# A change to a kernel

A Trainium2 kernel in raw Bass. Each change is traced through the code before it is run; then its result is given, and at the end why.

## The inputs

From the reference program:

~~~python
D_MODEL = 1024
BATCH = 1
SEQ = 1024
DEPTH = 1
DEC_BATCH = 8
DEC_SEQ = 4
PAST_LEN = 512
PAGE_SIZE = 128
N_META = 16
MIX_WIDTH = D_MODEL
POOL_WIDTH = MIX_WIDTH // 2
POOL_WINDOWS = (2, 4, 8, 16)
POOL_GROUP = POOL_WIDTH // len(POOL_WINDOWS)
POOL_HIST = max(POOL_WINDOWS) - 1
ATTN_WIDTH = MIX_WIDTH - POOL_WIDTH
HEAD_DIM = 64
N_HEADS = ATTN_WIDTH // HEAD_DIM
SB_BLOCK = 128
SB_BIAS_HI = -2.0
SB_BIAS_LO = -9.0
N_GROUPS = 4
EXPERTS_PER_GROUP = 8
N_EXPERTS = N_GROUPS * EXPERTS_PER_GROUP
TOP_K = 2
D_EXPERT = D_MODEL // 2
MOE_BLOCK = 64
EPS = 1e-6
kernel_name = 'hymba_pool_stickbreak_hmoe_step'
_drawn_inputs = setup_inputs
def setup_inputs(seed: int = 0) -> dict:
    key = jax.random.key(seed)
    ks = jax.random.split(key, 24)
    f32 = jnp.float32
    n_pages = PAST_LEN // PAGE_SIZE
    n_used = DEC_BATCH * n_pages
    n_phys = n_used + n_used // 4
    nrm = lambda k, shape, s: jax.random.normal(k, shape, f32) * s
    page_table = jax.random.permutation(ks[5], n_phys)[:n_used].reshape(DEC_BATCH, n_pages).astype(jnp.int32)
    sb_bias = jnp.broadcast_to(jnp.linspace(SB_BIAS_HI, SB_BIAS_LO, N_HEADS, dtype=f32), (DEPTH, N_HEADS)) + nrm(ks[20], (DEPTH, N_HEADS), 0.05)
    return {
        'x_prompt': nrm(ks[0], (BATCH, SEQ, D_MODEL), 1.0),
        'x_sample': nrm(ks[1], (DEC_BATCH, DEC_SEQ, D_MODEL), 1.0),
        'cache_k': nrm(ks[2], (DEPTH, n_phys, PAGE_SIZE, N_HEADS, HEAD_DIM), 1.0),
        'cache_v': nrm(ks[3], (DEPTH, n_phys, PAGE_SIZE, N_HEADS, HEAD_DIM), 1.0),
        'state_pool': nrm(ks[4], (DEPTH, DEC_BATCH, POOL_HIST, POOL_WIDTH), 1.0),
        'page_table': page_table,
        'meta_tokens': nrm(ks[6], (N_META, D_MODEL), 1.0),
        'norm_mix': 1.0 + nrm(ks[7], (DEPTH, D_MODEL), 0.02),
        'w_in': nrm(ks[8], (DEPTH, D_MODEL, POOL_WIDTH + 3 * ATTN_WIDTH), D_MODEL ** -0.5),
        'g_q': 1.0 + nrm(ks[9], (DEPTH, HEAD_DIM), 0.02),
        'g_k': 1.0 + nrm(ks[10], (DEPTH, HEAD_DIM), 0.02),
        'sb_bias': sb_bias,
        'w_pool': nrm(ks[11], (DEPTH, len(POOL_WINDOWS), POOL_GROUP, POOL_GROUP), POOL_GROUP ** -0.5),
        'pool_scale': 1.0 + nrm(ks[12], (DEPTH, POOL_WIDTH), 0.02),
        'w_out': nrm(ks[13], (DEPTH, MIX_WIDTH, D_MODEL), MIX_WIDTH ** -0.5),
        'norm_ffn': 1.0 + nrm(ks[14], (DEPTH, D_MODEL), 0.02),
        'w_group': nrm(ks[15], (DEPTH, D_MODEL, N_GROUPS), D_MODEL ** -0.5),
        'w_expert': nrm(ks[16], (DEPTH, D_MODEL, N_EXPERTS), D_MODEL ** -0.5),
        'w_gate': nrm(ks[17], (DEPTH, N_EXPERTS, D_MODEL, D_EXPERT), D_MODEL ** -0.5),
        'w_up': nrm(ks[18], (DEPTH, N_EXPERTS, D_MODEL, D_EXPERT), D_MODEL ** -0.5),
        'w_down': nrm(ks[19], (DEPTH, N_EXPERTS, D_EXPERT, D_MODEL), D_EXPERT ** -0.5),
    }
def setup_inputs(seed=0):
    import zlib
    import numpy as np
    out = dict(_drawn_inputs(seed))
    spreads = {}
    factors = {'g_q': 23.775, 'pool_scale': 2.938, 'norm_ffn': 3.341}
    for name, (base, spread) in spreads.items():
        noise = np.random.default_rng([zlib.crc32(name.encode()), seed]).standard_normal(out[name].shape)
        drawn = base * np.exp(spread * noise) if base else spread * noise
        out[name] = __import__('jax').numpy.asarray(drawn.astype(out[name].dtype))
    for name, factor in factors.items():
        out[name] = (out[name] * factor).astype(out[name].dtype)
    return out
~~~

## The kernel

This version passes the check below. Parts that the changes do not touch are left out, as marked.

~~~python
import math
import concourse.bass as bass
from concourse import mybir
F32 = mybir.dt.float32
F32R = mybir.dt.float32r
I32 = mybir.dt.int32
U32 = mybir.dt.uint32
ACT = mybir.ActivationFunctionType
ALU = mybir.AluOpType
AXX = mybir.AxisListType.X
P = 128
D = 1024
KT = D // P
SEQ, META = 1024, 16
TP = SEQ + META
DB, DS = 8, 4
TS = DB * DS
T = TP + TS
NT = -(-T // P)
ROWS = [min(P, T - P * t) for t in range(NT)]
LAST = NT - 1
TAILP = TP - P * LAST
H, HD = 8, 64
HP = H // 2
PW = 512
AW = H * HD
# ... lines 27 to 29 left out
PAST, PAGE = 512, 128
NPG = PAST // PAGE
EPS = 1e-6
CG = 256
NK = TP
SQ = 2
TAIL_Q = 32
NKS = PAST + ROWS[-1]
PIECES = [(0, 512), (512, 512), (1024, T - 1024)]
NE, NGRP, EPG = 32, 4, 8
F = D // 2
FT = F // P
CAP = 96
OVB = 2 * T // CAP
NBLK = NE + OVB
NCOL = NBLK + 3
# ... lines 46 to 50 left out
def row0(t):
    return P * t
class Chain:
    def __init__(self, eng, sem):
        self.eng, self.sem, self.n = eng, sem, 0
# ... lines 56 to 64 left out
def hybrid_step(nc, x_prompt, x_sample, cache_k, cache_v, state_pool, page_table, meta_tokens,
# ... lines 66 to 70 left out
    def place(name, shape, dtype, at):
        size = 4
        for n in shape[1:]:
            size *= n
        size = -(-size // 32) * 32
        assert base <= at and at + size <= end, (name, at, size, end)
        return nc.alloc_sbuf_tensor_at(name, shape, dtype, offset=at), at + size
    at_x = base
    xh, at = place("xh", [P, KT, T], F32R, at_x)
    xl, at_w = place("xl", [P, KT, T], F32R, at)
    w_raw, w_hi, w_lo = [], [], []
    at = at_w
    for i in range(2):
        for lst, nm, dt in ((w_raw, "w_raw", F32), (w_hi, "w_hi", F32R), (w_lo, "w_lo", F32R)):
            tns, at = place(f"{nm}{i}", [P, KT, CG], dt, at)
            lst.append(tns)
    at_q = at
    qT, at = place("qT", [P, HP, T], F32, at_q)
    kT, at = place("kT", [P, HP, T], F32, at)
    junk, _ = place("junk", [P, D], F32, at)
    vv, at_m = place("vv", [P, NT, AW], F32, at)
    xt = []
    at = at_m
    for i in range(3):
        tns, at = place(f"xt{i}", [P, D], F32, at)
        xt.append(tns)
    gmix, at = place("gmix", [P, D], F32, at)
    NKN = 3
    sq, kn = [], []
    for i in range(2):
        tns, at = place(f"sq{i}", [P, CG], F32, at)
        sq.append(tns)
    for i in range(NKN):
        tns, at = place(f"kn{i}", [P, CG], F32, at)
        kn.append(tns)
    ss, at = place("ss", [P, 2], F32, at)
    rs, at = place("rs", [P, 2], F32, at)
    hs, at = place("hs", [P, 2, 4], F32, at)
    hr, at = place("hr", [P, 2, 4], F32, at)
    at_c = at
    wp_sb, at = place("wp_sb", [P, NG, P], F32, at_c)
    hist, at = place("hist", [P, PW], F32, at)
    up_rows, at = place("up_rows", [TAILP, PW], F32, at)
    us_rows, at = place("us_rows", [TS, PW], F32, at)
    ident, at = place("ident", [P, P], F32, at)
    gq_bc, at = place("gq_bc", [P, HD], F32, at)
    gk_bc, at = place("gk_bc", [P, HD], F32, at)
    bias_bc, at = place("bias_bc", [P, H], F32, at)
    bias_tail, at = place("bias_tail", [P, 2], F32, at)
    bias_smp, at = place("bias_smp", [P, 1], F32, at)
    diag_mask, at = place("diag_mask", [P, P], F32, at)
    tail_mask, at = place("tail_mask", [P, TAILP], F32, at)
    smp_mask, at = place("smp_mask", [P, DB // SQ, ROWS[-1]], F32, at)
    pscale, at = place("pscale", [P, NG], F32, at)
    rcnt, at = place("rcnt", [P, 16], F32, at)
    pint, at = place("pint", [P, 4], I32, at)
    pflt, at = place("pflt", [P, 8], F32, at)
    col48, at = place("col48", [P, ROWS[-1]], F32, at)
    us_cols, at = place("us_cols", [P, NG, TS], F32, at)
    pt_sb, at = place("pt_sb", [1, DB * NPG], I32, at)
    at_u = at
    u_ext, at = place("u_ext", [P, NG, 16 + TP], F32, at_m)
    es, at = place("es", [P, NG, DB, 20], F32, at)
    d_tail, at = place("d_tail", [P, NG, ROWS[-1]], F32, at)
    wsmall = []
    for i in range(2):
        tns, at = place(f"wsmall{i}", [P, DB, 20], F32, at)
        wsmall.append(tns)
    assert at <= at_c
    wsum, at = [], at_u
    for i in range(2):
        tns, at = place(f"wsum{i}", [P, 16 + TP], F32, at)
        wsum.append(tns)
    sg, am, pb, aT = [], [], [], []
    pgv0, at = place("pgv0", [PAGE, NPG, AW], F32, at_w)
    for i in range(2):
        for lst, nm, shape in ((sg, "sg", [P, NK]), (am, "am", [P, NK]), (pb, "pb", [P, NK + 1]),
                               (aT, "aT", [P, NT, P])):
            tns, at = place(f"{nm}{i}", shape, F32, at)
            lst.append(tns)
    o_sb, at = place("o_sb", [P, AW], F32, at)
    assert at <= at_q, (at, at_q)
    pgk = []
    at = at_m
# ... lines 155 to 161 stand in the diff
    w_r, at = place("w_r", [P, KT, NGRP + NE], F32, at_u + 4 * D)
    lg, at = place("lg", [P, NT, NGRP + NE], F32, at)
    xmid, at_e = place("xmid", [P, NT, D], F32, at_q)
    def weights(nm, dtype, places):
        shapes = ([P, KT, F], [P, KT, F], [P, FT, D])
        return [place(f"{nm}{j}", shapes[j], dtype, at)[0] for j, at in enumerate(places)]
    size = 4 * KT * F
    e_raw = weights("e_raw", F32, [at_x, at_x + size, at_x + 2 * size])
    e_hi = weights("e_hi", F32R, [at_w, at_w + 2 * size, at_q])
    e_lo = weights("e_lo", F32R, [at_w + size, at_e, at_q + size])
    at_r = at_x + 3 * size
    assert at_w + 3 * size <= at_q and at_q + 2 * size <= at_e
# ... lines 174 to 180 stand in the diff
    assert at <= at_c, (at, at_c)
    at = at_c
    for i in range(2):
        tns, at = place(f"yo{i}", [CAP, D], F32, at)
        yo.append(tns)
    zrow, _ = place("zrow", [CAP, D], F32, at_c)
    row_oh, _ = place("row_oh", [P, NT, 2, CAP], F32, at_u)
    hT_hi, at = place("hT_hi", [P, FT, CAP], F32R, at_u)
    hT_lo, at = place("hT_lo", [P, FT, CAP], F32R, at)
    sgl, at = place("sgl", [CAP, F], F32, at)
    hid, at = place("hid", [CAP, F], F32, at)
    gffn, at = place("gffn", [P, D], F32, at_u)
# ... lines 193 to 200 stand in the diff
                          ("gw", [P, NT], F32), ("le", [P, NT, EPG], F32), ("tmp8", [P, NT, EPG], F32),
                          ("oh", [P, 2, NT, EPG], F32), ("mx", [P, 2, NT], F32), ("gt", [P, 2, NT], F32),
                          ("ek", [P, 2, NT, NE], F32), ("eb", [P, NT, NE], F32), ("cum", [P, NT, NE], F32),
                          ("key", [P, 2, NT], F32), ("keyi", [P, 2, NT], I32),
                          ("fieldi", [P, 3, 2, NT], I32), ("field", [P, 3, 2, NT], F32), ("kcol", [P, NE], F32), ("bk", [P, 2, NT], F32), ("rw", [P, 2, NT], F32), ("cl", [P, 2, NT], F32),
# ... lines 206 to 214 left out
    past, at = place("past", [1, OVB, NE], F32, small_at["ek"])
    assert at <= small_at["cum"]
    (gmx, goh, gex, gw, le, tmp8, oh, mx, gt, ek, eb, cum, key, keyi, fieldi, field, kcol, bk, rw, cl, cnt, nov, ovend, ovst,
     tab, tabf, vld, gtab, valid, tok, io4, io8, io128, io_one, jt, prow, nprow, before, ones, cmp_, ovm, ovmi, rsum) = small.values()
# ... lines 219 to 228 left out
    def t_ps(n):
        return bank[:, 4 + n % 2, :].rearrange("p (c n) -> p c n", n=P)
    units = []
# ... lines 232 to 246 left out
    def groups(u):
        ch = chunks(u)
# ... lines 249 to 259 left out
    def key_group(b, hp):
        return first_of_keys[b // SQ] + (b % SQ) * HP + hp
# ... lines 262 to 286 left out
    def o_ps(i):
        return bank[:, 6 + out_bank[outs[i]], :]
    def tile_of(i):
        return outs[i][1] if outs[i][0] == "tile" else None
    def out_rows(i):
        return 32 * SQ if tile_of(i) is None else P if tile_of(i) < LAST else TAILP
# ... lines 293 to 335 left out
    s_t = sem("banks_transposed")
    s_te = sem("banks_copied")
    s_av = sem("values_summed")
    s_os = sem("o_copied")
# ... lines 340 to 343 left out
    s_kld = [sem(f"k_page_loaded{i}") for i in range(2)]
    s_vld = [sem(f"v_page_loaded{i}") for i in range(2)]
    s_kTs = sem("past_k_copied")
# ... lines 347 to 359 left out
    s_lgp = sem("logits_product")
# ... lines 361 to 372 left out
    s_eh = [sem(f"{nm}_hi_ready") for nm in ("gate", "up", "down")]
    s_el = [sem(f"{nm}_lo_ready") for nm in ("gate", "up", "down")]
# ... lines 375 to 377 left out
    s_gl = [sem(f"gathered{i}") for i in range(2)]
# ... lines 379 to 392 left out
    s_dve = sem("dve_chain")
# ... lines 394 to 404 left out
    assert all(steps[s][0] in "qk" for s in range(NQK))
# ... lines 406 to 438 left out
    def since(eng, sem, value):
        if not (type(value) is int and value <= 0):
            eng.wait_ge(sem, value)
    def blocks(eng, first, body, last, further):
# ... lines 443 to 445 left out
        with eng.Fori(1, NE // 2 - 1) as i:
            for k in range(2):
                body(k, 2 * i + k)
        for b in range(NE - 2, NE):
# ... lines 450 to 459 stand in the diff
        def _(sp):
            def load_x(t):
# ... lines 462 to 469 left out
                else:
                    sp.dma_start(xt[t % 3][0:TAILP, :], x_prompt[0, lo:SEQ, :]).then_inc(s_xld[t % 3], 16)
                    sp.dma_start(xt[t % 3][TAILP:TAILP + TS, :],
                                 x_sample.rearrange("b s d -> (b s) d")).then_inc(s_xld[t % 3], 16)
            def load_w(n):
                kind, half = order[n]
# ... lines 476 to 481 left out
            sp.dma_start(gmix[:, :], norm_mix.to_broadcast([P, D])).then_inc(s_const, 16)
# ... lines 483 to 487 left out
            sp.dma_start(gq_bc[:, :], g_q.to_broadcast([P, HD])).then_inc(s_gain, 16)
            sp.dma_start(gk_bc[:, :], g_k.to_broadcast([P, HD])).then_inc(s_gain, 16)
            for s in range(NQK):
                kind, half, t = steps[s]
# ... lines 492 to 499 left out
                if s == 2 * NT:
                    sp.dma_start(hist[0:DB * HIST, :], state_pool.rearrange("b h w -> (b h) w")).then_inc(s_hld, 16)
# ... lines 502 to 516 left out
            sp.dma_start(pool_p, up_rows[TAILP - HIST:TAILP, :]).then_inc(s_ust, 16)
            sp.dma_start(u_scr, us_rows[:, :]).then_inc(s_uscr, 16)
            sp.dma_start(pool_s[:, 0:HIST - DS, :], state_pool[:, DS:HIST, :]).then_inc(s_ust, 16)
            sp.wait_ge(s_uscr, 16)
            sp.dma_start(pool_s[:, HIST - DS:HIST, :],
                         u_scr.rearrange("(b s) w -> b s w", s=DS)).then_inc(s_ust, 16)
            for s in range(NQK, NS):
                _, half, t = steps[s]
                r = ROWS[t]
                sp.wait_ge(s_v, s - NQK + 1)
                sp.dma_start(v_all[row0(t):row0(t) + r, half * CG:half * CG + CG],
                             vv[0:r, t, half * CG:half * CG + CG]).then_inc(s_vst, 16)
# ... lines 529 to 540 left out
            for g in range(NSG):
                for b in range(SQ * g, SQ * g + SQ):
                    if b >= 2:
                        sp.wait_ge(s_t, key_group(b - 2, HP - 1) + 1)
                    load_pages(cache_k, pgk[b % 2], s_kld[b % 2], b)
                for b in range(SQ * g, SQ * g + SQ):
                    if b >= 2:
                        sp.wait_ge(s_av, smp_summed(b - 2))
                    load_pages(cache_v, pgv[b % 2], s_vld[b % 2], b)
            def load_w_out(n):
                if n >= 2:
                    sp.wait_ge(s_whi, 8 + n - 1)
                    sp.wait_ge(s_wlo, 8 + n - 1)
# ... lines 554 to 560 stand in the diff
            sp.wait_ge(s_av, summed_at(NU - 1))
            load_w_out(1)
            for t in range(NT):
# ... lines 564 to 569 left out
                else:
                    sp.dma_start(xmid[0:TAILP, t, :], x_prompt[0, lo:SEQ, :]).then_inc(s_xr[t], 16)
# ... lines 572 to 575 left out
            def load_part(j, e, b):
                since(sp, s_el[j], 2 * b)
                part = (gate_v, up_v, down_v)[j][bass.ds(e, 1)].rearrange("a p k f -> (a p) k f")
                sp.dma_start(e_raw[j][:, :, :], part).then_inc(s_wl[j], 16)
            sp.wait_ge(s_zr, 1)
            sp.dma_start(n_scr[T:NY, :], zrow[:, :]).then_inc(s_yst, 16)
            sp.dma_start(y_all[T:NY, :], zrow[:, :]).then_inc(s_yst, 16)
            for t in range(NT):
                r = ROWS[t]
                sp.wait_ge(s_n2, t + 1)
# ... lines 586 to 596 stand in the diff
            load_part(1, 2, 2)
            with sp.Fori(3, NE) as b:
                load_part(0, b, b)
                load_part(2, b - 1, b - 1)
                load_part(1, b, b)
# ... lines 602 to 610 stand in the diff
                            load_part(j, e, o + NE)
            for i in range(NKN):
                sp.wait_ge(s_kst[i], 16 * len([s for s in range(2 * NT) if s % NKN == i]))
            sp.wait_ge(s_vst, 16 * 2 * NT)
        @block.gpsimd
        def _(pool):
# ... lines 617 to 637 left out
                pool.wait_ge(s_kst[i], 16 * len([s for s in range(2 * NT) if s % NKN == i]))
            chain.link(pool.memset(u_ext[:, :, 0:16], 0.0))
            pool.memset(es[:, :, :, 0:1], 0.0).then_inc(s_pad, 1)
# ... lines 641 to 647 stand in the diff
            pool.memset(lg[:, LAST, :], 0.0).then_inc(s_zr, 1)
            pool.wait_ge(s_zr, 1)
# ... lines 650 to 654 left out
            for out, pattern, first, mult in ((tok[:, :], [[P, NT]], -T, 1), (io4[:, :], [[1, NGRP]], -NGRP, 0),
                                              (io8[:, :], [[1, EPG]], -EPG, 0), (io128[:, :], [[1, P]], 0, 0), (io_one[:, :], [[1, P]], 1, 0),
                                              (jt[:, :], [[CAP, OVMAX]], CAP, 0), (nprow[:, :], [[0, 1]], 0, -1)):
                chain.link(pool.iota(out, pattern, base=first, channel_multiplier=mult,
# ... lines 659 to 664 stand in the diff
                if b >= 2:
                    pool.wait_ge(s_xt, b - 1)
                pool.indirect_dma_start(out=xg[i][0:CAP, :], out_offset=None, in_=n_scr,
                                        in_offset=bass.IndirectOffsetOnAxis(ap=gidx[i][:, 0:1].bitcast(U32), axis=0)
                                        ).then_inc(s_gl[i], 16)
            def block_io(b):
                gather(b + 3)
                pool.wait_ge(s_ya, b + 1)
                pool.wait_ge(s_yd, b + 1)
                pool.wait_ge(s_sx2, b + 1)
                pool.indirect_dma_start(out=y_all,
                                        out_offset=bass.IndirectOffsetOnAxis(ap=sidx[b % 2][:, 0:1].bitcast(U32), axis=0),
                                        in_=yo[b % 2][:, :], in_offset=None, compute_op=ALU.add,
                                        bounds_check=NY - 1).then_inc(s_sc, 16)
                pool.wait_ge(s_gl[(b + 3) % 2], 16 * ((b + 3) // 2 + 1))
                pool.wait_ge(s_sc, 16 * (b + 1))
# ... lines 681 to 684 left out
                gather(b)
            for b in range(NE):
# ... lines 687 to 695 stand in the diff
            def square(t):
                r = ROWS[t]
# ... lines 698 to 704 left out
            def norm_stages(i):
# ... lines 706 to 713 left out
                if 1 <= i <= NT:
                    t, r = i - 1, ROWS[i - 1]
                    act.wait_ge(s_xT, t + 1)
                    act.activation(xh[:, :, row0(t):row0(t) + r], xT_ps[:, :, 0:r], ACT.Copy).then_inc(s_xh, 1)
            def split_hi(n):
# ... lines 719 to 721 left out
                act.activation(w_hi[n % 2][:, :, :], w_raw[n % 2][:, :, :], ACT.Copy).then_inc(s_whi, 1)
# ... lines 723 to 726 left out
            for s in range(NQK + 3):
# ... lines 728 to 745 left out
                if 3 <= s < NQK + 3:
                    kind, half, t = steps[s - 3]
# ... lines 748 to 758 left out
            for i, (g, piece) in enumerate(usteps):
# ... lines 760 to 766 left out
                else:
                    act.activation(u_ext[:, g, 16 + lo:16 + TP], ps[:, 0:TAILP], ACT.Copy).then_inc(s_uc, 1)
                    act.activation(es[:, g, :, 16:20], ps[:, TAILP:TAILP + TS].rearrange("p (b j) -> p b j", j=DS),
                                   ACT.Copy).then_inc(s_uc, 1)
                    act.activation(us_cols[:, g, :], ps[:, TAILP:TAILP + TS], ACT.Copy).then_inc(s_uc, 1)
            act.wait_ge(s_ut, 1)
            act.activation(up_rows[:, :], bank[0:TAILP, 6, :], ACT.Copy).then_inc(s_ur, 1)
            act.activation(us_rows[:, :], bank[0:TS, 7, :], ACT.Copy).then_inc(s_ur, 1)
            split_hi(7)
            act.wait_ge(s_ssq, NT)
            for s in range(NQK, NS):
                _, half, t = steps[s]
                r = ROWS[t]
                act.wait_ge(s_pr, turn(s) + 1)
                act.activation(vv[0:r, t, half * CG:half * CG + CG], proj_ps(s)[0:r, :], ACT.Copy).then_inc(s_v, 1)
# ... lines 782 to 787 left out
            def sigmoid(u):
# ... lines 789 to 798 left out
                act.activation(sg[u % 2][:, NK - w:NK], z_ps(u)[:, 0:w], ACT.Sigmoid, bias=bias,
                               scale=HD ** -0.5).then_inc(s_sg, 1)
            def copy_banks(u):
                for j, group in enumerate(groups(u)):
                    n = first_group(u) + j
                    act.wait_ge(s_t, n + 1)
# ... lines 805 to 809 left out
                    if len(full) < len(group):
                        c, keys = group[-1]
                        last = act.activation(aT[u % 2][0:keys, c, :], t_ps(n)[0:keys, len(full), :], ACT.Copy)
                    last.then_inc(s_te, 1)
            def copy_o(u):
                i, ends = out_of(u)
                if ends:
# ... lines 817 to 823 stand in the diff
                if ends and t is not None:
                    r = out_rows(i)
                    act.wait_ge(s_oT, i + 1)
                    act.activation(xh[:, HP:KT, row0(t):row0(t) + r],
                                   o_ps(i).rearrange("p (c n) -> p c n", n=P)[:, :, 0:r], ACT.Copy).then_inc(s_oh, 1)
                if t is None:
                    act.wait_ge(s_oT, i + 1)
                    for half in range(2):
                        rows = slice(64 * half, 64 * half + 64)
# ... lines 833 to 836 left out
            def copy_keys(g):
                for b in range(SQ * g, SQ * g + SQ):
                    for hp in range(HP):
# ... lines 840 to 846 stand in the diff
                act.wait_ge(s_wld[n % 2], 16 * (4 + n // 2 + 1))
                if n < 2:
# ... lines 849 to 851 left out
                act.activation(w_hi[n % 2][:, :, :], w_raw[n % 2][:, :, :], ACT.Copy).then_inc(s_whi, 1)
# ... lines 853 to 868 left out
            for t in range(NT + 2):
# ... lines 870 to 880 left out
                if t >= 2:
                    i, r = t - 2, ROWS[t - 2]
                    act.wait_ge(s_n2T, i + 1)
                    if i >= 2:
                        act.wait_ge(s_lgp, i - 1)
                    act.activation(nT[i % 2][:, :, 0:r], norm_ps(i)[:, :, 0:r], ACT.Copy).then_inc(s_n2c, 1)
# ... lines 887 to 900 left out
            def weight_whole(j, b):
                for half in range(2):
                    weight_hi(j, b, half)
# ... lines 904 to 954 left out
        def _(dve):
# ... lines 956 to 980 left out
            def norm_heads(s):
                kind, half, t = steps[s]
# ... lines 983 to 1037 left out
            for h in range(H):
                rows = slice(32 * (h % 4), 32 * (h % 4) + 32)
# ... lines 1040 to 1043 left out
            def diff(g):
# ... lines 1045 to 1069 left out
                dve.tensor_tensor(u[:, 0:w - 1], sums[:, 0:w - 1], u[:, 0:w - 1], ALU.subtract).then_inc(s_d, 1)
                dve.wait_ge(s_d, g + 1)
            def pool_lo(g):
                for piece in range(3):
# ... lines 1074 to 1076 left out
                    dve.scalar_tensor_tensor(out=xl[:, g, lo:lo + n], in0=wide_ps(NS + NUS + i)[:, 0:n],
                                             scalar=pscale[:, g:g + 1], in1=xh[:, g, lo:lo + n].bitcast(F32),
                                             op0=ALU.mult, op1=ALU.subtract).then_inc(s_pl, 1)
# ... lines 1080 to 1083 left out
            for g in range(NG):
                pool_lo(g)
            dve.wait_ge(s_pad, 2)
# ... lines 1087 to 1093 stand in the diff
            last.then_inc(s_qz, 1)
            def weigh(u):
                kind, w = units[u][0], width(u)
# ... lines 1097 to 1109 left out
                if u >= 2:
                    dve.wait_ge(s_t, first_group(u - 2) + len(groups(u - 2)))
                dve.tensor_tensor(am[u % 2][:, lo:NK], row[:, lo:NK], prod[:, lo + 1:NK + 1], ALU.mult).then_inc(s_am, 1)
                dve.wait_ge(s_am, u + 1)
            def lo_o(u):
                i, ends = out_of(u)
                t = tile_of(i)
                if ends and t is not None:
                    r = P if t < LAST else TAILP
                    dve.wait_ge(s_oh, i + 1)
                    dve.tensor_tensor(xl[:, HP:KT, row0(t):row0(t) + r],
                                      o_ps(i).rearrange("p (c n) -> p c n", n=P)[:, :, 0:r],
                                      xh[:, HP:KT, row0(t):row0(t) + r].bitcast(F32), ALU.subtract).then_inc(s_ol, 1)
                if t is None:
                    dve.wait_ge(s_oh, i + 1)
                    dve.wait_ge(s_act, outs[i][1] + 1)
                    for half in range(2):
                        rows = slice(64 * half, 64 * half + 64)
# ... lines 1128 to 1134 left out
            def split_out_lo(n):
# ... lines 1136 to 1138 left out
                dve.tensor_tensor(w_lo[n % 2][:, :, :], w_raw[n % 2][:, :, :], w_hi[n % 2][:, :, :].bitcast(F32),
                                  ALU.subtract).then_inc(s_wlo, 1)
# ... lines 1141 to 1192 left out
            def weight_lo(j, b, half):
                h = e_raw[j].shape[1] // 2
                k = slice(h * half, h * half + h)
                dve.wait_ge(s_eh[j], 2 * b + half + 1)
                dve.tensor_tensor(e_lo[j][:, k, :], e_raw[j][:, k, :], e_hi[j][:, k, :].bitcast(F32),
                                  ALU.subtract).then_inc(s_el[j], 1)
            def weight_whole(j, b):
                for half in range(2):
                    weight_lo(j, b, half)
            first_best(goh[:, :, :], gmx[:, :], lg[:, :, 0:NGRP], io4, NGRP)
            dve.tensor_tensor(gex[:, :, :], lg[:, :, 0:NGRP], wide(gmx[:, :], NGRP), ALU.subtract).then_inc(s_gx, 1)
# ... lines 1204 to 1212 left out
            dve.tensor_tensor(gt[:, 1, :], mx[:, 1, :], mx[:, 0, :], ALU.subtract).then_inc(s_gx, 1)
# ... lines 1214 to 1223 left out
            chain.link(dve.reciprocal(gw[:, :], gw[:, :]))
            chain.link(dve.tensor_scalar(gt[:, 0, :], gt[:, 1, :], 1.0, None, ALU.add))
# ... lines 1226 to 1232 stand in the diff
            for t in range(1, NT):
                chain.link(dve.tensor_tensor(cum[:, t, :], totals[:, t - 1, :], cum[:, t - 1, :], ALU.add))
            chain.link(dve.tensor_tensor(cnt[:, :], totals[:, LAST, :], cum[:, LAST, :], ALU.add))
            chain.link(dve.tensor_tensor(cum[:, :, :], bank[:, 6, 0:NT * NE].rearrange("p (t e) -> p t e", t=NT),
# ... lines 1237 to 1273 left out
            for k in range(2):
                chain.done(dve.tensor_tensor(row_oh[:, :, k, :], over(io_one[:, 0:CAP], NT), wide(rw[:, k, :], CAP), ALU.is_equal))
                chain.link(dve.tensor_tensor(col_oh[:, :, k, 0:NCOL], over(io128[:, 0:NCOL], NT), wide(cl[:, k, :], NCOL),
                                             ALU.is_equal))
                chain.link(dve.tensor_tensor(col_oh[:, :, k, NCOL:2 * NCOL], col_oh[:, :, k, 0:NCOL], wide(gt[:, k, :], NCOL),
# ... lines 1279 to 1285 stand in the diff
            chain.link(dve.scalar_tensor_tensor(out=tabf[:, :], in0=vld[:, :], scalar=nprow[0:CAP, :], in1=tabf[:, :],
                                                op0=ALU.mult, op1=ALU.add))
            chain.link(dve.tensor_copy(gtab[:, :], bank[0:CAP, 5, NCOL:2 * NCOL]))
# ... lines 1289 to 1291 left out
            def name_gather(b, i):
                dve.wait_ge(s_gl[i], 16 * (b // 2) if type(b) is int else 8 * (b - i))
# ... lines 1294 to 1300 left out
            def block_lo(b, i):
                dve.wait_ge(s_xe, b + 1)
                dve.tensor_tensor(xel[i][:, :, :], xT_ps[:, :, 0:CAP], xeh[i][:, :, :].bitcast(F32),
                                  ALU.subtract).then_inc(s_xc, 1)
# ... lines 1305 to 1309 left out
            def hidden_lo(b):
                dve.wait_ge(s_hh, b + 1)
                dve.tensor_tensor(hT_lo[:, :, :], hT_ps, hT_hi[:, :, :].bitcast(F32), ALU.subtract).then_inc(s_hl, 1)
            def right_half(b, i):
                dve.wait_ge(s_dp, 2 * b + 2)
# ... lines 1315 to 1324 stand in the diff
                chain.link(dve.tensor_tensor(past[:, :, :], ends_, blocks_, ALU.is_le))
# ... lines 1326 to 1332 stand in the diff
                hidden_lo(b)
                name_gather(b + 3, 1 - i)
                name_scatter(b, i)
                weight_whole(1, b + 1)
                if not (type(b) is int and b == NE - 2):
# ... lines 1338 to 1362 left out
        def _(pe):
# ... lines 1364 to 1381 left out
            def project(s):
                kind, half, t = steps[s]
# ... lines 1384 to 1420 left out
            for i, (g, piece) in enumerate(usteps):
# ... lines 1422 to 1424 left out
                lo, cols = PIECES[piece]
# ... lines 1426 to 1444 left out
            for i, (g, piece) in enumerate(usteps):
                lo, cols = PIECES[piece]
# ... lines 1447 to 1452 left out
                pe.matmul(wide_ps(NS + NUS + i)[:, 0:cols], wp_sb[:, g, :], d, start=True, stop=True).then_inc(s_pm, 1)
            def scores(u):
# ... lines 1455 to 1458 left out
                if u >= 2:
                    pe.wait_ge(s_sg, u if kind == "tail" else u - 1)
                z = z_ps(u)
                if kind == "full":
                    _, t, h = units[u]
                    rows = slice(64 * (h % 2), 64 * (h % 2) + 64)
# ... lines 1465 to 1468 left out
                elif kind == "tail":
                    for j in range(4):
                        h = 4 * units[u][1] + j
                        rows = slice(64 * (h % 2), 64 * (h % 2) + 64)
                        for lo in range(0, w, 512):
                            n = min(512, w - lo)
                            last = pe.matmul(z[32 * j:32 * j + 32, lo:lo + n],
                                             qT[rows, h // 2, row0(LAST):row0(LAST) + TAIL_Q],
                                             kT[rows, h // 2, lo:lo + n], start=True, stop=True)
                else:
                    g = units[u][1]
                    if g == 0:
# ... lines 1481 to 1505 stand in the diff
                for j, group in enumerate(groups(u)):
                    n = first_group(u) + j
                    if n >= 2:
                        pe.wait_ge(s_te, n - 1)
# ... lines 1510 to 1512 left out
                    last.then_inc(s_t, 1)
            def sum_values(u):
                kind = units[u][0]
                i, _ = out_of(u)
                pe.wait_ge(s_te, first_group(u) + len(groups(u)))
                if freed_by[outs[i]] is not None and (kind == "smp" or units[u][-1] == 0):
                    pe.wait_ge(s_ol, outs.index(freed_by[outs[i]]) + 1)
                ch = chunks(u)
                if kind == "full":
                    h = units[u][2]
                    for c, keys in ch:
                        last = pe.matmul(o_ps(i)[:, h * HD:(h + 1) * HD], aT[u % 2][0:keys, c, :],
# ... lines 1525 to 1546 stand in the diff
                if ends:
                    r, step = out_rows(i), P if tile_of(i) is not None else P - 2 * DS
                    pe.wait_ge(s_os, i + 1)
                    for c in range(HP):
# ... lines 1551 to 1699 left out
    for name, shape in _OUTS.items():
# ... lines 1701 to 1708 left out
~~~

## The check

Each version is built for the chip and then run in the instruction-level simulator with its race detector on. The run must end, and the outputs must be finite and agree with the reference within bounds. A version can fail by a data race, a semaphore race, a deadlock, NaN or inf, wrong values, a read of memory that it has not written, or a refusal by the build. The simulator fills memory that was never written with NaN and refuses most reads of bytes that still belong to an earlier tile. The race detector takes semaphore waits and drains, with what follows from them, as order. Queue order serves between TensorE's matmuls and transposes, except in the row-tile case below; on another engine it does not order a compute instruction's write after an earlier compute instruction's read, whatever the distance. It also counts as data races, when nothing orders them, two engines on one PSUM bank and 32-partition quadrant, reads included; two matmuls from different row tiles of one tiling mode into one bank and quadrant; and two Pool instructions in which different Q7 cores both read or both write the same 16 partitions, the cores being counted from each operand's start partition. A wait on an engine's compute instruction covers its earlier compute instructions. Most reads of SBUF or PSUM bytes last written under another tensor's name are refused, padding included.

## Change 1, to the kernel above

~~~diff
--- before.py
+++ after.py
@@ -155,7 +155,7 @@
     for i in range(2):
         tns, at = place(f"pgk{i}", [PAGE, NPG, AW], F32, at)
         pgk.append(tns)
-    qz, at = place("qz", [P, DB, HP, 32], F32, at)
+    qz, at = place("qz", [P, HP, DB, 32], F32, at)
     assert at <= at_c
     pgv = [pgv0, place("pgv1", [PAGE, NPG, AW], F32, at_c)[0]]
     kTs, at_end = place("kTs", [P, HP, PAST], F32, at_u)
@@ -174,7 +174,11 @@
     xg, xeh, xel, yo, gidx, sidx, gcol = [], [], [], [], [], [], []
     at = at_e + size
     for i in range(2):
-        for lst, nm, shape, dt in ((xg, "xg", [P, D], F32), (xeh, "xeh", [P, KT, CAP], F32R), (xel, "xel", [P, KT, CAP], F32R),
+        tns, at = place(f"xg{i}", [P, D], F32, at)
+        xg.append(tns)
+    at_x2 = at
+    for i in range(2):
+        for lst, nm, shape, dt in ((xeh, "xeh", [P, KT, CAP], F32R), (xel, "xel", [P, KT, CAP], F32R),
                                    (gidx, "gidx", [CAP, 1], I32), (sidx, "sidx", [CAP, 1], I32), (gcol, "gcol", [CAP, 1], F32)):
             tns, at = place(f"{nm}{i}", shape, dt, at)
             lst.append(tns)
@@ -193,8 +197,8 @@
     nT = [place(f"nT{i}", [P, KT, P], F32, at_e + 4 * D * i)[0] for i in range(2)]
     junk2, at = place("junk2", [P, D], F32, at_e + 8 * D)
     assert at <= at_e + size
-    col_oh, at = place("col_oh", [P, NT, 2, 2 * NCOL], F32, at_e)
-    assert at <= at_e + size
+    col_oh, at = place("col_oh", [P, NT, 2, 2 * NCOL], F32, at_x2)
+    assert at <= at_x2 + 16 * KT * CAP
     small, small_at = {}, {}
     at = at_r
     for nm, shape, dt in (("gmx", [P, NT], F32), ("goh", [P, NT, NGRP], F32), ("gex", [P, NT, NGRP], F32),
@@ -450,10 +454,11 @@
             last(b)
         eng.wait_ge(s_tab, 1)
         n_over = eng.value_load(ovmi[0:1, OVB:OVB + 1], min_val=0, max_val=OVB)
-        with eng.Fori(0, OVB // 2) as i:
-            for k in range(2):
-                with eng.If(n_over > 2 * i + k):
-                    further(k, 2 * i + k + NE)
+        with eng.If(n_over > 0):
+            with eng.Fori(0, OVB // 2) as i:
+                for k in range(2):
+                    with eng.If(n_over > 2 * i + k):
+                        further(k, 2 * i + k + NE)
     blk = nc.Block()
     with nc.allow_non_contiguous_dma(reason="small vectors and broadcasts"), blk as block:
         @block.sync
@@ -554,7 +559,7 @@
                 sp.dma_start(w_raw[n % 2][:, :, :], w_out_v[:, :, n * CG:n * CG + CG]).then_inc(s_wld[n % 2], 16)
             sp.wait_ge(s_av, smp_summed(DB - 1))
             load_w_out(0)
-            sp.wait_ge(s_kTs, DB)
+            sp.wait_ge(s_kTs, DB * HP)
             sp.dma_start(gffn[:, :], norm_ffn.to_broadcast([P, D])).then_inc(s_wr, 16)
             sp.dma_start(w_r[:, :, 0:NGRP], w_group.rearrange("(kt p) e -> p kt e", p=P)).then_inc(s_wr, 16)
             sp.dma_start(w_r[:, :, NGRP:NGRP + NE], w_expert.rearrange("(kt p) e -> p kt e", p=P)).then_inc(s_wr, 16)
@@ -586,11 +591,13 @@
                 sp.dma_start(n_scr[row0(t):row0(t) + r, :], xg[t % 2][0:r, :]).then_inc(s_nst[t % 2], 16)
             sp.wait_ge(s_wo, len(wsteps))
             load_part(0, 0, 0)
+            load_part(1, 0, 0)
             for t in range(NT):
                 sp.dma_start(y_all[row0(t):row0(t) + ROWS[t], :], xmid[0:ROWS[t], t, :]).then_inc(s_yst, 16)
-            load_part(1, 0, 0)
             load_part(2, 0, 0)
             load_part(0, 1, 1)
+            for i in range(2):
+                sp.wait_ge(s_gl[i], 16)
             load_part(1, 1, 1)
             load_part(2, 1, 1)
             load_part(0, 2, 2)
@@ -602,9 +609,8 @@
             load_part(2, NE - 1, NE - 1)
             sp.wait_ge(s_tab, 1)
             n_over = sp.value_load(ovmi[0:1, OVB:OVB + 1], min_val=0, max_val=OVB)
-            with sp.Fori(0, OVB // 2) as i:
-                for k in range(2):
-                    o = 2 * i + k
+            with sp.If(n_over > 0):
+                with sp.Fori(0, OVB) as o:
                     with sp.If(n_over > o):
                         e = sp.value_load(ovmi[0:1, bass.ds(o, 1)], min_val=0, max_val=NE - 1)
                         for j in range(3):
@@ -641,7 +647,7 @@
             pool.wait_ge(s_pl, NUS)
             pool.wait_ge(s_ut, 1)
             pool.memset(qz[:, :, :, :], 0.0).then_inc(s_pad, 1)
-            pool.wait_ge(s_kTs, DB)
+            pool.wait_ge(s_kTs, DB * HP)
             pool.wait_ge(s_te, key_group(DB - 1, HP - 1) + 1)
             pool.wait_ge(s_av, summed_at(NU - 1))
             chain.link(pool.memset(zrow[:, :], 0.0))
@@ -659,6 +665,13 @@
                                      allow_small_or_imprecise_dtypes=True))
             pool.iota(prow[:, :], [[0, 1]], base=T, channel_multiplier=1,
                       allow_small_or_imprecise_dtypes=True).then_inc(s_tbl, 1)
+            pool.wait_ge(s_lgp, NT)
+            for j in range(2):
+                for half in range(2):
+                    k = slice(KT // 2 * half, KT // 2 * (half + 1))
+                    pool.wait_ge(s_eh[j], half + 1)
+                    pool.tensor_tensor(e_lo[j][:, k, :], e_raw[j][:, k, :], e_hi[j][:, k, :].bitcast(F32),
+                                       ALU.subtract).then_inc(s_el[j], 1)
             def gather(b):
                 i = b % 2
                 pool.wait_ge(s_ix, b + 1)
@@ -687,9 +700,10 @@
                 block_io(b)
             pool.wait_ge(s_tab, 1)
             n_over = pool.value_load(ovmi[0:1, OVB:OVB + 1], min_val=0, max_val=OVB)
-            for o in range(OVB):
-                with pool.If(n_over > o):
-                    block_io(NE + o)
+            with pool.If(n_over > 0):
+                for o in range(OVB):
+                    with pool.If(n_over > o):
+                        block_io(NE + o)
         @block.scalar
         def _(act):
             chain = Chain(act, s_act)
@@ -817,7 +831,14 @@
                     act.wait_ge(s_av, summed_at(u))
                     if i >= 1:
                         act.wait_ge(s_oT, i)
-                    act.activation(o_sb[0:out_rows(i), :], o_ps(i)[0:out_rows(i), :], ACT.Copy).then_inc(s_os, 1)
+                    if units[u][0] == "tail":
+                        for h in range(H):
+                            cols = slice(HD * h, HD * (h + 1))
+                            last = act.activation(o_sb[0:TAILP, cols], o_ps(i)[32 * (h % 4):32 * (h % 4) + TAILP, cols],
+                                                  ACT.Copy)
+                    else:
+                        last = act.activation(o_sb[0:out_rows(i), :], o_ps(i)[0:out_rows(i), :], ACT.Copy)
+                    last.then_inc(s_os, 1)
             def hi_o(u):
                 i, ends = out_of(u)
                 t = tile_of(i)
@@ -840,7 +861,7 @@
                         n = key_group(b, hp)
                         act.wait_ge(s_t, n + 1)
                         if b >= 1:
-                            act.wait_ge(s_kTs, b)
+                            act.wait_ge(s_kTs, HP * (b - 1) + hp + 1)
                         last = act.activation(kTs[:, hp, :], bank[:, 4 + n % 2, :], ACT.Copy)
                         last.then_inc(s_te, 1)
             def split_out_hi(n):
@@ -1087,7 +1108,7 @@
             dve.wait_ge(s_ke, NQK)
             for h in range(H):
                 rows = slice(64 * (h % 2), 64 * (h % 2) + 64)
-                last = dve.tensor_copy(qz[rows, :, h // 2, DS * h:DS * h + DS],
+                last = dve.tensor_copy(qz[rows, h // 2, :, DS * h:DS * h + DS],
                                        qT[rows, h // 2, TP:T].rearrange("p (b j) -> p b j", j=DS))
                 if h < H - 1:
                     chain.done(last)
@@ -1226,7 +1247,6 @@
             chain.link(dve.reciprocal(gt[:, 0, :], gt[:, 0, :]))
             chain.link(dve.tensor_tensor(gt[:, 0, :], gt[:, 0, :], gw[:, :], ALU.mult))
             chain.link(dve.tensor_tensor(gt[:, 1, :], gt[:, 1, :], gt[:, 0, :], ALU.mult))
-            weight_lo(0, 0, 0)
             dve.wait_ge(s_rkp, 1)
             totals = bank[:, 7, 0:NT * NE].rearrange("p (t e) -> p t e", t=NT)
             chain.link(dve.memset(cum[:, 0, :], 0.0))
@@ -1279,7 +1299,6 @@
                                              ALU.mult))
                 dve.tensor_tensor(col_oh[:, :, k, 0:NCOL], col_oh[:, :, k, 0:NCOL], wide(tok[:, :], NCOL),
                                   ALU.mult).then_inc(s_ohr, 1)
-            weight_lo(0, 0, 1)
             dve.wait_ge(s_tbp, 1)
             chain.link(dve.tensor_scalar(vld[:, :], bank[0:CAP, 5, 0:NCOL], 0.0, None, ALU.is_lt))
             chain.link(dve.tensor_scalar(tabf[:, :], bank[0:CAP, 5, 0:NCOL], prow[0:CAP, :], None, ALU.add))
@@ -1315,10 +1334,10 @@
                 dve.wait_ge(s_sx, b + 1)
                 dve.tensor_scalar(yo[i][:, 512:D], bank[0:CAP, 7, :], gcol[i][:, 0:1], None, ALU.mult).then_inc(s_yd, 1)
             def first_dve():
-                weight_whole(1, 0)
                 name_gather(2, 0)
                 block_lo(0, 0)
                 block_lo(1, 1)
+                weight_whole(2, 0)
                 chain.link(dve.tensor_copy(ovm[0:1, OVB:OVB + 1], ovend[0:1, NE - 1:NE]))
                 ends_ = ovend[0:1, :].rearrange("p (x e) -> p x e", x=1).to_broadcast([1, OVB, NE])
                 blocks_ = io128[0:1, 0:OVB].rearrange("p (o x) -> p o x", x=1).to_broadcast([1, OVB, NE])
@@ -1326,7 +1345,6 @@
                 chain.link(dve.reduce_sum(ovm[0:1, 0:OVB], past[:, :, :], axis=AXX))
                 chain.link(dve.tensor_scalar(ovm[0:1, 0:OVB], ovm[0:1, 0:OVB], float(NE - 1), None, ALU.min))
                 dve.tensor_copy(ovmi[0:1, 0:OVB + 1], ovm[0:1, 0:OVB + 1]).then_inc(s_tab, 1)
-                weight_whole(2, 0)
                 weight_whole(0, 1)
             def block_dve(i, b):
                 hidden(b)
@@ -1481,25 +1499,27 @@
                         pe.wait_ge(s_qz, 1)
                     for j in range(SQ):
                         b = SQ * g + j
-                        past_keys(b)
-                        pe.wait_ge(s_te, key_group(b, HP - 1) + 1)
+                        pe.wait_ge(s_kld[b % 2], 16 * NPG * (b // 2 + 1))
+                        def past_scores(hp):
+                            pe.wait_ge(s_te, key_group(b, hp) + 1)
+                            pe.matmul(z[32 * j:32 * j + 32, 0:PAST], qz[:, hp, b, :], kTs[:, hp, :],
+                                      start=(hp == 0), stop=(hp == HP - 1)).then_inc(s_kTs, 1)
                         for hp in range(HP):
-                            last = pe.matmul(z[32 * j:32 * j + 32, 0:PAST], qz[:, b, hp, :], kTs[:, hp, :],
-                                             start=(hp == 0), stop=(hp == HP - 1))
-                        last.then_inc(s_kTs, 1)
-                        for hp in range(HP):
-                            last = pe.matmul(z[32 * j:32 * j + 32, PAST:NKS], qz[:, b, hp, :],
-                                             kT[:, hp, row0(LAST):T], start=(hp == 0), stop=(hp == HP - 1))
+                            past_keys(b, hp)
+                            if hp >= 2:
+                                past_scores(hp - 2)
+                        for hp in range(HP - 2, HP):
+                            past_scores(hp)
+                    for hp in range(HP):
+                        last = pe.matmul(z[0:32 * SQ, PAST:NKS], qz[:, hp, SQ * g:SQ * g + SQ, :].rearrange("p b e -> p (b e)"),
+                                         kT[:, hp, row0(LAST):T], start=(hp == 0), stop=(hp == HP - 1))
                 last.then_inc(s_z, 1)
-            def past_keys(b):
-                i = b
-                pe.wait_ge(s_kld[i % 2], 16 * NPG * (i // 2 + 1))
-                for hp in range(HP):
-                    n = key_group(b, hp)
-                    pe.wait_ge(s_te, n - 1)
-                    for j in range(NPG):
-                        last = pe.transpose(t_ps(n)[:, j, :], pgk[i % 2][:, j, hp * P:(hp + 1) * P], ident[:, :])
-                    last.then_inc(s_t, 1)
+            def past_keys(b, hp):
+                n = key_group(b, hp)
+                pe.wait_ge(s_te, n - 1)
+                for j in range(NPG):
+                    last = pe.transpose(t_ps(n)[:, j, :], pgk[b % 2][:, j, hp * P:(hp + 1) * P], ident[:, :])
+                last.then_inc(s_t, 1)
             def transpose_weights(u):
                 pe.wait_ge(s_am, u + 1)
                 lo, rows = NK - width(u), height(u)
@@ -1525,22 +1545,22 @@
                                          vv[0:keys, c, h * HD:(h + 1) * HD], start=(c == 0), stop=(c == ch[-1][0]))
                     last.then_inc(s_av, 1)
                 elif kind == "tail":
-                    for j in range(4):
-                        h = 4 * units[u][1] + j
-                        for c, keys in ch:
-                            last = pe.matmul(o_ps(i)[0:TAILP, h * HD:(h + 1) * HD],
-                                             aT[u % 2][0:keys, c, 32 * j:32 * j + TAILP],
-                                             vv[0:keys, c, h * HD:(h + 1) * HD], start=(c == 0), stop=(c == ch[-1][0]))
+                    cols = slice(4 * HD * units[u][1], 4 * HD * (units[u][1] + 1))
+                    for c, keys in ch:
+                        last = pe.matmul(o_ps(i)[:, cols], aT[u % 2][0:keys, c, :], vv[0:keys, c, cols],
+                                         start=(c == 0), stop=(c == ch[-1][0]))
                     last.then_inc(s_av, 1)
                 else:
                     g = units[u][1]
+                    c, keys = ch[-1]
+                    pe.matmul(o_ps(i)[0:32 * SQ, :], aT[u % 2][0:keys, c, 0:32 * SQ], vv[0:keys, LAST, :],
+                              start=True, stop=False)
                     for j in range(SQ):
                         b = SQ * g + j
                         pe.wait_ge(s_vld[b % 2], 16 * NPG * (b // 2 + 1))
-                        for c, keys in ch:
-                            values = pgv[b % 2][:, c, :] if c < NPG else vv[0:keys, LAST, :]
-                            last = pe.matmul(o_ps(i)[32 * j:32 * j + 32, :], aT[u % 2][0:keys, c, 32 * j:32 * j + 32],
-                                             values, start=(c == 0), stop=(c == ch[-1][0]))
+                        for c in range(NPG):
+                            last = pe.matmul(o_ps(i)[32 * j:32 * j + 32, :], aT[u % 2][:, c, 32 * j:32 * j + 32],
+                                             pgv[b % 2][:, c, :], start=False, stop=(c == NPG - 1))
                         last.then_inc(s_av, 1)
             def transpose_o(u):
                 i, ends = out_of(u)
~~~

### Trace

1. Hunks in order.
 - `qz` becomes `[P, HP, DB, 32]`.
 - `xg0`, `xg1` are placed first; `xeh/xel/gidx/sidx/gcol` follow at `at_x2`.
 - `col_oh` moves from `at_e` to `at_x2`.
 - Overflow loops get an outer `If(n_over > 0)`; SP uses one `Fori(0, OVB)`.
 - `s_kTs` now counts DB*HP.
 - SP issues `load_part(1,0,0)` earlier and waits on `s_gl`.
 - Pool makes `e_lo[0]`, `e_lo[1]` for block 0; DVE loses those instructions.
 - ACT copies the tail output per head, and `copy_keys` has new wait values.
 - DVE fills the new `qz` layout and `weight_whole(2,0)` comes before `s_tab`.
 - PE interleaves past transposes and scores; value sums for tail and smp are merged.

2. `qz` size is 8*4*32*4 = 4096 B in either order. The writer `qz[rows, h // 2, :, DS*h:DS*h+DS]` is [64, 8, 4], and `qT[..., TP:T]` rearranged is [64, 8, 4]. Reader `qz[:, hp, b, :]` gives 32 columns. The merged reader `SQ*g:SQ*g+SQ` is 64 adjacent elements, so `(b e)` is one run. Consistent.

3. `col_oh` size: T = 1072, NT = 9, OVB = 22, NBLK = 54, NCOL = 57. That is 9*2*114*4 = 8208 B, against 16*8*96 = 12288. It covers `xeh0` (0..3072), `xel0` (..6144), the three small tensors (..6240) and part of `xeh1`. Can `gidx0` or `xeh0` be written while PE reads `col_oh`? DVE passes `dve.wait_ge(s_tbp, 1)` before the table from which names are taken, and ACT's `xeh0` needs the gather, hence `s_ix`. Ordered.

4. Earlier tenants of the new `col_oh` and `xg1` bytes: at_m = at_q+52736 and at_e+size = at_q+53248, so `xg1` spans at_m+4608..8704 and `col_oh` at_m+8704..16912. These cover `pgk0`, `pgk1` and the start of `qz` (at_m+16384). PE read those during attention. The second norm's `xg` staging and the one-hots come after output-projection matmuls, and PE matmuls complete in program order, so a wait on them covers the reads. The total before `at_c` does not grow.

5. Pool's `e_lo[1]` lies at at_e..at_e+16384, over `nT0`, `nT1`, `junk2`. Who still reads there? `pool.wait_ge(s_lgp, NT)` is the product of all nine tiles, so `nT` has been read and every `junk2` write that preceded a norm is behind it. `e_lo[0]` at at_w+16384 covers `w_lo0` and `w_raw1`; their splits fed PE before the logits. With `col_oh` gone from at_e, no DVE write meets Pool's.

6. `s_el` counts. Pool gives 2 on `s_el[0]` and 2 on `s_el[1]` for block 0, replacing DVE's 2 and 2. Can DVE's block-1 increments mix with them? `weight_lo(0,1,0)` waits `s_eh[0]` >= 3; that needs `load_part(0,1,1)`, which waits `s_el[0]` >= 2, Pool's second. The same holds for part 1. No wait can be met by the wrong increment. Reads `e_raw`, `e_hi` follow `s_eh[j] >= half+1`. All operands are SBUF and start at partition 0, legal on GpSimd, with each core on its own partitions.

7. Does Pool's wait for `s_eh[1]` >= 2 before `gather(0)` close a cycle? It needs part 1 loaded: SP issues it right after `s_wo`. It also needs ACT's `weight_hi(1,0)`, whose place in ACT's program is left out. Formerly DVE did `weight_whole(1,0)` before `block_lo(0,0)`, which suggests ACT makes it early, but the printed lines do not decide it. No cycle can be shown.

8. SP's `s_gl[i]` >= 16 before `load_part(1,1,1)`: gathers 0 and 1 need DVE names and Pool's block-0 splits, which need only parts 0 and 1 of block 0, issued earlier. `load_part(0,1,1)` needs `s_el[0]` >= 2, from Pool before its gathers. Gather 2 on `s_gl[0]` is named only after gather 0's 16, so 16 is unambiguous.

9. DVE's moved `weight_whole(2,0)` waits `s_eh[2]`; `e_raw[2]` is loaded before the `s_gl` waits. `e_lo[2]` at at_q+size overlies `xmid`, and its write still follows ACT's `s_eh[2]`, as before the move; the guard of `e_hi[2]` on the `y_all` stores is left out. `s_tab` is waited for only after the main blocks.

10. Removed `weight_lo` calls drop DVE waits on `s_eh[0]` and `s_eh[1]`. Neighbouring DVE writes are small tables, `row_oh`, `col_oh`, `gidx` and `xel`, none of which lies on `e_raw[0..1]`, `e_hi[0..1]`. The waits carried nothing else visible.

11. Past keys, b=0, first group n0. Transposes n0, n0+1 run; `past_keys(0,2)` waits `s_te` >= n0+1; then `past_scores(0)` waits n0+1; hp=3 waits n0+2; scores 1, 2, 3 follow; `s_kTs` = 4. For b=1, ACT's copy hp=0 waits `s_kTs` >= 1, hp=3 waits 4: exactly the reader of `kTs[:, hp]` for b=0. Last, b=7, hp=3: ACT waits 28, already given. The final count is 32 = DB*HP, as SP and Pool now wait. No cycle; all `kTs` overwrites are guarded.

12. Score banks: `z[32j.., 0:512]` starts at hp=0 in its own quadrant, and the interleaved transposes do not disturb it, being in other banks, 4/5. `z[0:64, 512:560]` starts once and accumulates four in another bank. No group is cleared midway.

13. Tail values: aT columns are (j, query) 4*32 = 128, `vv` gives 256 columns. Row block 32j, head column 4u+j is the wanted result; ACT takes `[32*(h%4):+16, cols]`, for h=5 rows 32..47, columns 320..383. Starts are multiples of 32. Unit 1's start clears only bits, after unit 0 ended; data stays. Cross-head blocks are unused, and each output row depends only on its own aT column. The freed-bank wait stands before unit 0, and `s_os` is on the last of eight copies, covering the earlier ones.

14. Smp values: the first matmul writes `[0:64, :]` with start=True, K=48, all 512 columns, setting bits in quadrants 0 and 1. Four page matmuls per b add with start=False. The sum is the same five chunks in another order. `s_av` still rises once per b, so `smp_summed` holds. The `pgv` waits are kept.

15. Overflow: the o range is 0..21 in each form; SP's `load_part(j, e, o + NE)` keeps the count. With n_over = 0 all engines skip alike.

16. Forecast: no fault follows from printed lines. The riskiest new access is Pool's write of `e_lo[1]` over `nT` and `junk2`, closed by `pool.wait_ge(s_lgp, NT)`. The remaining risk is ACT's unseen order around `weight_hi(1,0)`. A pass is expected.

Verdict before the run: it passes the check (chance of passing: 82 in 100).

### Result

The version passed the check.

## Why change 1 passed

A near version failed with a data race:

~~~text
RaceCondition: Single-core race (core 0)
WRITE(col_oh_152) without proper synchronization with prior op WRITE(e_lo1_126) which is Pool instruction #34, but this WRITE is only synchronized with Pool instructions through #33.
Prior Instruction I-1488 :  PL TensorTensor wait:S[up_hi_ready]>=1 out=[dt.float32r@e_lo1_126_set:[[4096, 128], [1, 2048]]] in=[dt.float32@e_raw1_120_set:[[4096, 128], [1, 2048]], dt.float32@e_hi1_123_set:[[4096, 128], [1, 2048]]] op=AluOpType.subtract  update:S[up_lo_ready]++1
[cut]
~~~

From that version to this one (the hunks that bear on the fault; 8 others are left out):

~~~diff
--- before.py
+++ after.py
@@ -175,5 +175,9 @@
     at = at_e + size
     for i in range(2):
-        for lst, nm, shape, dt in ((xg, "xg", [P, D], F32), (xeh, "xeh", [P, KT, CAP], F32R), (xel, "xel", [P, KT, CAP], F32R),
+        tns, at = place(f"xg{i}", [P, D], F32, at)
+        xg.append(tns)
+    at_x2 = at
+    for i in range(2):
+        for lst, nm, shape, dt in ((xeh, "xeh", [P, KT, CAP], F32R), (xel, "xel", [P, KT, CAP], F32R),
                                    (gidx, "gidx", [CAP, 1], I32), (sidx, "sidx", [CAP, 1], I32), (gcol, "gcol", [CAP, 1], F32)):
             tns, at = place(f"{nm}{i}", shape, dt, at)
@@ -194,6 +198,6 @@
     junk2, at = place("junk2", [P, D], F32, at_e + 8 * D)
     assert at <= at_e + size
-    col_oh, at = place("col_oh", [P, NT, 2, 2 * NCOL], F32, at_e)
-    assert at <= at_e + size
+    col_oh, at = place("col_oh", [P, NT, 2, 2 * NCOL], F32, at_x2)
+    assert at <= at_x2 + 16 * KT * CAP
     small, small_at = {}, {}
     at = at_r
@@ -660,9 +666,11 @@
             pool.iota(prow[:, :], [[0, 1]], base=T, channel_multiplier=1,
                       allow_small_or_imprecise_dtypes=True).then_inc(s_tbl, 1)
-            for half in range(2):
-                k = slice(KT // 2 * half, KT // 2 * (half + 1))
-                pool.wait_ge(s_eh[1], half + 1)
-                pool.tensor_tensor(e_lo[1][:, k, :], e_raw[1][:, k, :], e_hi[1][:, k, :].bitcast(F32),
-                                   ALU.subtract).then_inc(s_el[1], 1)
+            pool.wait_ge(s_lgp, NT)
+            for j in range(2):
+                for half in range(2):
+                    k = slice(KT // 2 * half, KT // 2 * (half + 1))
+                    pool.wait_ge(s_eh[j], half + 1)
+                    pool.tensor_tensor(e_lo[j][:, k, :], e_raw[j][:, k, :], e_hi[j][:, k, :].bitcast(F32),
+                                       ALU.subtract).then_inc(s_el[j], 1)
             def gather(b):
                 i = b % 2
~~~

The riskiest place is `e_lo[1]`, which starts at `at_e` and spans 16384 bytes. The original also put `col_oh` there. It was safe because `weight_whole(1, 0)` in `first_dve` stood after `dve.wait_ge(s_tbp, 1)`.

Giving block 0's split to Pool removes that protection. The near version kept `col_oh` at `at_e`. Its message names DVE's write of `col_oh` against Pool instruction #34, the `e_lo1` subtract, with DVE synchronized only through #33. No wait ran from Pool's split to the one-hot writes.

This version places `col_oh` at `at_x2`, which equals `at_e + size + 8192`, so the two ranges are disjoint. The 8208 bytes fit under `16 * KT * CAP` = 12288. The new neighbours are `xeh0`, `xel0`, the small tensors and part of `xeh1`. They are first filled only after table names exist, behind `dve.wait_ge(s_tbp, 1)`.

The older tenants `nT0`, `nT1` and `junk2` still share bytes with `e_lo[1]`. `pool.wait_ge(s_lgp, NT)` holds Pool until the logits products are done. The near version lacked that wait, but its message does not show that hazard; the wait alone was not run.

The deciding rule, that writes of one memory by two engines need a synchronized order, comes from the check and the message.

On a chip. No chip run of this version is shown, and a pass in the simulator leaves that open.

The trace in hindsight. Step 5 decided it: it found Pool's new write over `nT0`, `nT1` and `junk2`, closed it with `s_lgp`, and noted that `col_oh` had left `at_e`. Steps 3 and 4 closed the new location. The sums recount correctly: 8208, 12288, 52736, 53248, 28 and 32. Step 7 rested on ACT's left-out order of `weight_hi(1, 0)`, and step 9 on a left-out guard of `e_hi[2]`. The pass shows that no hang and no reported race arose from either in the simulator. Step 3 also leaned on unprinted placement of the `s_tbp` increment; the pass settles that for the simulator too.

To carry over. When work moves from one engine to another, list every tensor that shares its output bytes and find a wait for each, because a wait that the first engine had already passed may have been the only protection.
